# Transformer block: attention with decay, windowed pooling, gated feed-forward in Winograd products

A Trainium2 kernel in Tile, and a series of changes to it. Each change is traced through the code, then its result is given.

The kernel normalises 1024 tokens in eight 128-row blocks, runs attention for eight heads beside a pooling branch, and adds the projected result to the residual rows x2, which lie in the slots of pool xw. Each residual row then gets its second norm on ScalarE, GpSimd and VectorE, is transposed by TensorE in `turn2`, and is combined by `upper_blocks` and `lower_steps` into operand blocks for seven products per feed-forward group. Float32 operands are split into a high and a low part, and `mm3` accumulates three matmuls per term in PSUM. Raw gate and up weights and most of their sums later take over the xw slots, while the first sums and the features rotate through ten "h" slots of pool work. Tracked reads and writes and slot releases order the engines, and the list `order` chains VectorE work through `tc.issue_after(at.ins)`.

## The inputs

The reference program's inputs, by name, type and shape:

~~~text
x: float32 [1, 1024, 1024]
norm1_g: float32 [1, 1024]
w_in: float32 [1, 1024, 2056]
b_forget: float32 [1, 8]
w_pool: float32 [1, 4, 128, 128]
pool_scale: float32 [1, 512]
w_out: float32 [1, 1024, 1024]
norm2_g: float32 [1, 1024]
w_gate: float32 [1, 1024, 2816]
w_up: float32 [1, 1024, 2816]
w_down: float32 [1, 2816, 1024]
final_g: float32 [1024]
~~~

## The kernel

This version passes the check below. Parts that the changes do not touch are left out, as marked.

~~~python
from contextlib import ExitStack
import concourse.bass as bass
import concourse.tile as tile
from concourse import mybir
from concourse.masks import make_identity
from concourse._compat import with_exitstack
F32 = mybir.dt.float32
R = mybir.dt.float32r
AF = mybir.ActivationFunctionType
ALU = mybir.AluOpType
PSUM = bass.MemoryType.PSUM
DRAM = bass.MemoryType.DRAM
P = 128
S = 1024
D = 1024
NT = S // P
ND = D // P
H = 8
HD = 64
NPAIR = H // 2
AW = H * HD
F0 = 3 * AW
U0 = F0 + H
WINDOWS = (2, 4, 8, 16)
HALO = 16
D_FF = 2816
NF = D_FF // P
NG = NF // 2
EPS = 1e-6
BIG = 1e38
AUG = 4
VW = 4 * HD
def f32(ap):
    return ap.bitcast(F32)
# ... lines 35 to 51 left out
):
    nc = tc.nc
    xf, of = x[0], out[0]
    def pool(name, side="left", **kw):
        g = tc.tile_pool(name=name, bufs=1, side=side, reuse_waits="tile", **kw)
        return g
    const = ctx.enter_context(pool("const"))
    stat = ctx.enter_context(pool("stat", "right"))
    stat.tile([P, 24], F32, name="edge_right")
    ident = const.tile([P, P], F32, name="ident")
    wmask = const.tile([P, S], F32, name="wmask")
    dram = ctx.enter_context(tc.tile_pool(name="dram", bufs=1, space=DRAM))
# ... lines 64 to 66 left out
    def psum_pool(name):
        if ps_pool[0] is not None:
            ps_pool[0].__exit__(None, None, None)
        if name:
            ps_pool[0] = pool(name, space=PSUM)
            ps_pool[1] = ps_pool[0].__enter__()
    def bank(name, tag, bufs, n=1):
        shape = [P, 512] if n == 1 else [P, n, 512]
        return ps_pool[1].tile(shape, F32, tag=tag, bufs=bufs, name=name)
    neg_half = const.tile([P, 1], F32, name="neg_half")
    nc.vector.memset(neg_half, -0.5)
    first = const.tile([P, 1], F32, name="first")
    nc.scalar.activation(out=first, in_=neg_half, func=AF.Exp)
    make_identity(nc, ident)
    nc.gpsimd.memset(wmask, 0.0)
    nc.gpsimd.affine_select(
        out=wmask[:, S - P :],
        in_=wmask[:, S - P :],
        pattern=[[-1, P]],
        compare_op=ALU.is_ge,
        fill=BIG,
        base=0,
        channel_multiplier=1,
    )
    rcount = const.tile([P, HALO], F32, name="rcount")
    for t in range(HALO):
        nc.gpsimd.memset(rcount[:, t : t + 1], 1.0 / (t + 1))
    pscale = const.tile([P, len(WINDOWS)], F32, name="pscale")
    const.tile([P, 56], F32, name="edge_left")
    mixd = dram.tile([ND, P, S], F32, name="mixd")
    augd = dram.tile([H, 2 * AUG, S], F32, name="augd")
    def split(hi, lo, src, eng=nc.vector):
        nc.scalar.activation(out=hi, in_=src, func=AF.Copy)
        return eng.tensor_tensor(out=lo, in0=src, in1=f32(hi), op=ALU.subtract)
    def inv_rms(pl, ss, name):
        ms = pl.tile([P, 1], F32, tag="ms", bufs=4, name=f"ms_{name}")
        nc.gpsimd.tensor_scalar(
            out=ms, in0=ss, scalar1=1.0 / D, scalar2=EPS, op0=ALU.mult, op1=ALU.add
        )
        rstd = pl.tile([P, 1], F32, tag="rstd", bufs=4, name=f"rstd_{name}")
        nc.gpsimd.tensor_tensor(out=rstd, in0=ms, in1=neg_half, op=ALU.pow)
        return rstd
    def rms_rows(pl, src, gb, dst, name, spare=False, junk=None):
        ss = pl.tile([P, 1], F32, tag="ss", bufs=4, name=f"ss_{name}")
        nc.scalar.activation(out=dst if junk is None else junk, in_=src, func=AF.Square, accum_out=ss)
        rstd = inv_rms(pl, ss, name)
        if spare:
            nc.scalar.activation(out=dst, in_=src, func=AF.Copy, scale=rstd)
            nc.gpsimd.tensor_tensor(out=dst, in0=dst, in1=gb, op=ALU.mult)
        else:
            return nc.vector.scalar_tensor_tensor(
                out=dst, in0=src, scalar=rstd, in1=gb, op0=ALU.mult, op1=ALU.mult
            )
    def transpose_split(src, hi, lo, tt, name, tag):
        sl = slice(tt * P, (tt + 1) * P)
        for a in range(2):
            z = bank(f"tr{a}_{name}", *tag).rearrange("p (c t) -> p c t", t=P)
            for c in range(4):
                d0 = (4 * a + c) * P
                nc.tensor.transpose(z[:, c, :], src[:, d0 : d0 + P], ident)
            cs = slice(4 * a, 4 * a + 4)
            copy = nc.scalar.activation(out=hi[:, cs, sl], in_=z, func=AF.Copy)
            nc.vector.tensor_tensor(out=lo[:, cs, sl], in0=z, in1=f32(hi[:, cs, sl]), op=ALU.subtract)
            if a == 0:
                first_copy = copy
        return first_copy
    mark = {}
    def mm3(ps, lh, ll, rh, rl, start, stop, read_open=False):
        kw = dict(skip_group_check=read_open)
        nc.tensor.matmul(ps, lh, rh, start=start, stop=False, **kw)
        nc.tensor.matmul(ps, lh, rl, start=False, stop=False, **kw)
        mark["mm"] = nc.tensor.matmul(ps, ll, rh, start=False, stop=stop, **kw)
    def wsplit(pl, src, name, tags=("wh", "wl"), nb=2, eng=nc.vector):
        wr = wpool.tile([P, 1024], F32, tag="wr", bufs=2, name=f"r_{name}")
        dst = wr if len(src.shape) == 2 else wr.rearrange("p (c e) -> p c e", e=src.shape[2])
        nc.sync.dma_start(out=dst, in_=src)
        if len(tags) == 1:
            both = pl.tile([P, 2, 1024], R, tag=tags[0], bufs=nb, name=f"hl_{name}")
            wh, wl = both[:, 0, :], both[:, 1, :]
        else:
            wh = pl.tile([P, 1024], R, tag=tags[0], bufs=nb, name=f"h_{name}")
            wl = pl.tile([P, 1024], R, tag=tags[1], bufs=nb, name=f"l_{name}")
        split(wh, wl, wr, eng)
        return wh, wl
    def page_tiles(to, name):
        pl, tags, nb = to[0], to[1] if len(to) > 1 else ("wh", "wl"), to[2] if len(to) > 2 else 2
        if len(tags) == 1:
            both = pl.tile([P, 2, 1024], R, tag=tags[0], bufs=nb, name=f"hl_{name}")
            return both[:, 0, :], both[:, 1, :]
        return tuple(pl.tile([P, 1024], R, tag=t, bufs=nb, name=f"{x}_{name}") for x, t in zip("hl", tags))
    def chunk(wt, e):
        return wt.rearrange("p (c e) -> p c e", e=e)
# ... lines 159 to 161 left out
    hTh = hpool.tile([P, ND, S], R, name="hTh")
    hTl = hpool.tile([P, ND, S], R, name="hTl")
    vpool = vpool_g.__enter__()
    vt = {}
    def vtile(p):
        vt[p] = vpool.tile([P, NT, 2, 2 * HD], R, tag=("va", "vb", "vc", "va")[p], bufs=1, name=f"v{p}")
    def vsplit(ps, tt, p0):
        for k in range(2):
            src = ps[:, k * P : (k + 1) * P].rearrange("p (h e) -> p h e", e=HD)
            vh = vt[p0 + k][:, tt, :, 0:HD]
            vl = vt[p0 + k][:, tt, :, HD : 2 * HD]
            nc.scalar.activation(out=vh, in_=src, func=AF.Copy)
            nc.vector.tensor_tensor(out=vl, in0=src, in1=f32(vh), op=ALU.subtract)
    psum_pool("ps_early")
    with pool("early", "right") as ep:
        xts = {}
        def e2(name, dt=F32):
            return ep.tile([P, HALO + S], dt, tag="e2", bufs=9, name=name)
        def xload(tt):
            xts[tt] = ep.tile([P, D], F32, tag="x", bufs=4, name=f"x{tt}") if tt < 4 else e2(f"x{tt}")[:, 0:D]
            nc.sync.dma_start(out=xts[tt], in_=xf[tt * P : (tt + 1) * P, :])
        VF = VW + H
        HC = ND // 2
        xload(0)
        gb = ep.tile([P, D], F32, name="g1b")
        nc.scalar.dma_start(out=gb, in_=norm1_g[0].partition_broadcast(P))
        wvr = ep.tile([P, ND, VW], F32, name="wvr")
        wfr = ep.tile([P, ND, H], F32, name="wfr")
        wvh = ep.tile([P, ND, VF], R, name="wvh")
        wvl = ep.tile([P, ND, VF], R, name="wvl")
        for a in range(2):
            cs = slice(a * HC, (a + 1) * HC)
            nc.sync.dma_start(out=wvr[:, cs, :], in_=w_in_r[:, cs, 2 * AW : 2 * AW + VW])
            if a == 0:
                nc.sync.dma_start(out=wfr, in_=w_in_r[:, :, F0 : F0 + H])
        for tt in range(1, NT):
            xload(tt)
        junk = ep.tile([P, D], mybir.dt.bfloat16, name="junk")
        bfb = ep.tile([P, 2 * H], F32, name="bfb")[:, 0:H]
# ... lines 201 to 203 left out
        for n in range(28):
            nc.tensor.transpose(warm[:, 0:P], ident, ident)
        vtile(0)
        vtile(1)
        fl = ep.tile([P, NT, H], F32, name="fl")
        copies = []
        def v_split(*quarters):
            for q in quarters:
                cs = slice(2 * q, 2 * q + 2)
                split(wvh[:, cs, 0:VW], wvl[:, cs, 0:VW], wvr[:, cs, :])
        for tt in range(NT):
            xn = xts[tt]
            with ExitStack() as order:
                if tt >= 2:
                    order.enter_context(tc.issue_after(copies[tt - 2].ins))
                rms_rows(ep, xn, gb, xn, f"a{tt}", junk=junk)
            if tt == 0:
# ... lines 221 to 224 left out
            if tt == 0:
                with tc.issue_after(copies[0].ins):
                    v_split(2, 3)
            ts = slice(tt * P, (tt + 1) * P)
            ps = bank(f"v01_{tt}", "s", 4)
            for c in range(ND):
# ... lines 231 to 233 left out
        def ft(name):
            return ep.tile([P, NT, H], F32, name=name)
        fa, fe, fz, fz2, fs, fm = (ft(n) for n in ("fa", "fe", "fz", "fz2", "fs", "fm"))
        nc.vector.tensor_scalar(out=fa, in0=fl, scalar1=-1.0, scalar2=None, op0=ALU.mult)
        nc.vector.tensor_tensor(out=fa, in0=fa, in1=fl, op=ALU.min)
        nc.scalar.activation(out=fe, in_=fa, func=AF.Exp)
        nc.vector.tensor_scalar(out=fz2, in0=fe, scalar1=2.0, scalar2=None, op0=ALU.add)
        nc.vector.reciprocal(out=fz2, in_=fz2)
        nc.vector.tensor_tensor(out=fz, in0=fe, in1=fz2, op=ALU.mult)
        nc.vector.tensor_tensor(out=fz2, in0=fz, in1=fz, op=ALU.mult)
        nc.vector.tensor_scalar(
            out=fs, in0=fz2, scalar1=1.0 / 17, scalar2=1.0 / 15, op0=ALU.mult, op1=ALU.add
        )
        for n in range(13, 0, -2):
            nc.vector.tensor_tensor(out=fs, in0=fs, in1=fz2, op=ALU.mult)
            nc.vector.tensor_scalar(out=fs, in0=fs, scalar1=1.0 / n, scalar2=None, op0=ALU.add)
        nc.vector.tensor_tensor(out=fs, in0=fs, in1=fz, op=ALU.mult)
        nc.vector.tensor_scalar(out=fm, in0=fl, scalar1=0.0, scalar2=None, op0=ALU.min)
        nc.vector.scalar_tensor_tensor(
            out=fs, in0=fs, scalar=-2.0, in1=fm, op0=ALU.mult, op1=ALU.add
        )
        def decay():
            lfT = []
            for a in range(2):
                lfT.append(bank(f"lf{a}", "t", 4))
                for tt in range(4):
                    nc.tensor.transpose(lfT[a][0:H, tt * P : (tt + 1) * P], fs[:, 4 * a + tt, :], ident)
            def row(name, dt=F32):
                return ep.tile([P, S], dt, tag="x", bufs=4, name=name)[0:H, :]
            one, cc = row("one"), row("cc")
            zero = wmask[0:H, 0:512]
            chl = [row("chi", R), row("clo", R)]
# ... lines 266 to 278 left out
        def mix(g):
            (ph, pl), (wph, wpl) = phl[g], wps[g]
            for tb in range(2):
                ts = slice(tb * 512, (tb + 1) * 512)
                ps = bank(f"m{g}_{tb}", *(("s", 4) if g > 1 else rotate("tp", 2)))
                mm3(ps, wph, wpl, ph[:, ts], pl[:, ts], True, True)
                if g > 1:
                    mo = e2(f"mo{g}_{tb}")[:, 0:512]
                else:
                    mo = ap_.tile([P, 512], F32, tag="th", bufs=3, name=f"mo{g}_{tb}")
                nc.scalar.activation(out=mo, in_=ps, func=AF.Copy, scale=pscale[:, g : g + 1])
                nc.sync.dma_start(out=mixd[NPAIR + g, :, ts], in_=mo)
        us, pfs, phl, wps = {}, {}, {}, {}
        def group_project(g, mid=None):
            wh, wl = wsplit(wpool, w_in_r[:, :, U0 + g * P : U0 + (g + 1) * P], f"u{g}", eng=nc.gpsimd)
            wh, wl = chunk(wh, P), chunk(wl, P)
            wpr = ep.tile([P, P], F32, tag="wpr", bufs=2, name=f"wpr{g}")
            nc.sync.dma_start(out=wpr, in_=w_pool[0, g])
            wpp, nb = (ep, 2) if g > 1 else (hpool, 2)
            wps[g] = [wpp.tile([P, P], R, tag=t, bufs=nb, name=f"{t}{g}") for t in ("wph", "wpl")]
# ... lines 299 to 335 left out
        def group_split(g, tiles):
            phl[g] = [t[:, 0:S] for t in tiles]
            split(*phl[g], pfs[g][:, 0:S])
        def early_split(g):
            group_split(g, [e2(f"ph{g}", R), e2(f"pl{g}", R)])
        pf01 = vpool.tile([P, 2, S], F32, tag="vc", bufs=1, name="pf01")
# ... lines 342 to 354 left out
    def rotate(tag, n):
        turns[tag] += 1
        return f"{tag}{turns[tag] % n}", 1
# ... lines 358 to 360 left out
    def stack(name, j):
        return ap_.tile([P, S], R, tag=f"st{j}", bufs=6, name=name)
    def project(p, between=None):
# ... lines 364 to 367 left out
        for kind in range(2):
# ... lines 369 to 372 left out
            if staged:
                lows = wpool.tile([P, 2, 512], R, tag="wr", bufs=2, name=f"lo{kind}_{p}")
# ... lines 375 to 382 left out
            for tb in range(2):
# ... lines 384 to 389 left out
                hi = ap_.tile([P, 512], R, tag="hi", bufs=2, name=f"hi{kind}_{p}_{tb}")
# ... lines 391 to 431 left out
    def scores(h, i):
# ... lines 433 to 437 left out
        pr = ap_.tile([P, (2 * (i // 2) + 2) * P], F32, tag=f"pr{i // 2}", bufs=2, name=f"p{h}_{i}")
        mn = 3e38
        for n0 in range(0, n, 512):
# ... lines 441 to 444 left out
            now = ap_.tile([P, 1], F32, tag="mn", bufs=8, name=f"mn{h}_{i}_{n0}")
# ... lines 446 to 450 left out
        rs = ap_.tile([P, 1], F32, tag="rs", bufs=4, name=f"rs{h}_{i}")
        nc.scalar.activation(out=pr[:, :n], in_=pr[:, :n], func=AF.Exp, scale=-1.0, bias=mn, accum_out=rs)
        rr = ap_.tile([P, 1], F32, tag="rr", bufs=4, name=f"rr{h}_{i}")
# ... lines 454 to 458 left out
    def turn(h, sb, pc):
# ... lines 460 to 468 left out
        th = ap_.tile([P, 512], R, tag="th", bufs=3, name=f"th{h}_{sb}_{pc}")
        tl = ap_.tile([P, 512], R, tag="tl", bufs=3, name=f"tl{h}_{sb}_{pc}")
# ... lines 471 to 473 left out
    def values(h, sb, po, piece):
        p, j = divmod(h, 2)
        spans, th, tl = piece
        for s, o, first in spans:
            wd = (2 - first) * P
            for part in (th, tl):
                mark["pv"] = nc.tensor.matmul(
                    po[:, first * P : 2 * P], vt[p][:, s, j, :], part[:, o : o + wd],
                    start=(s == 0 and part is th), stop=(s == 2 * sb + 1 and part is tl),
                )
    def combine(h, sb, po):
        p, j = divmod(h, 2)
        mine = slice(j * HD, (j + 1) * HD)
        other = slice((1 - j) * HD, (2 - j) * HD)
        tmp = ap_.tile([P, 256], F32, tag="tmp", bufs=2, name=f"tmp{h}_{sb}")
        at = ap_.tile([P, 256], F32, tag="at", bufs=2, name=f"at{h}_{sb}")
        nc.scalar.activation(out=tmp[mine, :], in_=po[other, 0:256], func=AF.Copy)
        nc.vector.tensor_tensor(out=at[mine, :], in0=po[mine, 0:256], in1=tmp[mine, :], op=ALU.add)
        nc.sync.dma_start(out=mixd[p, mine, sb * 256 : (sb + 1) * 256], in_=at[mine, :])
    NSB = NT // 2
    jobs = [(h, sb) for h in range(H) for sb in range(NSB)]
    AHEAD = {0: [], 1: [], 2: [], 3: []}
# ... lines 496 to 506 left out
        def tr(pc):
            held.append(turn(h, sb, pc))
        def pv(pc):
            values(h, sb, po, held[pc])
# ... lines 511 to 524 left out
    LOOK = 1
    begun = set()
    def attend(p, fill, counts, drain=True):
# ... lines 528 to 533 left out
        for n in range(2 * NSB):
            steps = job_steps(2 * NSB * p + n)
            quota = counts[n]
            given = 0
            for k, step in enumerate(steps):
                for f in step:
                    f()
                want = quota * (k + 1) // len(steps)
                while given < want and next(fill, StopIteration) is not StopIteration:
                    given += 1
        if drain:
            for _ in fill:
                pass
    for n, _ in enumerate(project(0)):
        if n in (1, 9):
            g = 1 if n == 1 else 0
# ... lines 550 to 552 left out
    def both(*gens):
        for g in gens:
            yield from g
    attend(0, project(1), [5, 4, 4, 3, 8, 6, 6, 0])
    attend(1, both(project(2), project_v23()), [10, 7, 6, 8, 10, 8, 12, 0])
    W, VB, VC = (wpool,), (vpool, ("vb",), 1), (vpool, ("vc",), 1)
    ST0, ST1 = (ap_, ("st0", "st0"), 6), (ap_, ("st1", "st1"), 6)
    raw_pages = {}
    def raw_page(kind, c, pl, tag):
        t = raw_pages[kind, c] = pl.tile([P, 1024], F32, tag=tag, bufs=2, name=f"r_{kind}{c}")
        nc.sync.dma_start(out=t, in_=mixd[c] if kind == "mix" else w_out[0, c * P : (c + 1) * P, :])
    def split_page(kind, c, to, eng):
        pages = page_tiles(to, f"{kind}{c}")
        split(*pages, raw_pages.pop((kind, c)), eng)
        return pages
    ahead = {}
    def first_chunk():
        for kind, to in (("mix", VB), ("wo", W)):
            raw_page(kind, NPAIR, wpool, "wr")
            ahead[kind] = [split_page(kind, NPAIR, to, nc.gpsimd)]
        raw_page("mix", NPAIR + 1, wpool, "wr")
    attend(2, project(3, first_chunk), [5, 2, 1, 6, 14, 7, 7, 1])
    hpool_g.__exit__(None, None, None)
    ORDER = (0, 4, 1, 5, 2, 3, 6, 7)
    xw = ctx.enter_context(pool("xw"))
    XW = (("r1", 2), ("r0", 2), ("s1", 1), ("s2", 1), ("s3", 1), ("s4", 1))
    def xw_tile(tag, name, shape=None):
        return xw.tile(list(shape or (P, dict(XW)[tag], 1024)), F32, tag=tag, bufs=1, name=name)
    def xw_rows(order, name):
        rows, left = {}, list(order)
        for tag, n in XW:
            t = xw_tile(tag, f"{name}_{tag}")
            for k in range(n):
                rows[left.pop(0)] = t[:, k, :]
        return rows
    x2 = xw_rows([tt for a in range(NT // 2) for tt in (a, a + NT // 2)], "x2")
    junk2 = xw.tile([P, D], mybir.dt.bfloat16, name="junk2")
    x2d = [dram.tile([P, D], F32, name=f"x2d{tt}") for tt in range(NT)]
    def x2_load(tt):
        nc.sync.dma_start(out=x2[tt], in_=xf[tt * P : (tt + 1) * P, :])
    op_g = pool("outp")
    op = op_g.__enter__()
    row_banks = [("m", 2)]
    row_count = [0]
    def rows2(lhs, rhs, tt, name):
        ts = slice(tt * P, (tt + 1) * P)
        for hf in range(2):
            hs = slice(hf * 512, (hf + 1) * 512)
            ps = bank(f"{name}_{tt}_{hf}", *row_banks[row_count[0] % len(row_banks)])
            row_count[0] += 1
            for n, ((lh, ll), (rh, rl)) in enumerate(zip(lhs, rhs)):
                mm3(ps, lh[:, ts], ll[:, ts], rh[:, hs], rl[:, hs], n == 0, n == len(lhs) - 1)
            nc.vector.tensor_tensor(out=x2[tt][:, hs], in0=ps, in1=x2[tt][:, hs], op=ALU.add)
            yield
    M, O = (op, ("mh", "ml")), (op, ("oh", "ol"))
    last = {}
    def first_rows():
# ... lines 610 to 620 left out
        ]
        for n, tt in enumerate(ORDER):
            if n + 2 < NT:
                x2_load(ORDER[n + 2])
# ... lines 625 to 632 left out
    def second_rows():
        for k, (kind, c, to) in enumerate(
            (("wo", 1, O), ("mix", 1, M), ("wo", 2, O), ("mix", 2, M), ("wo", 3, W))
        ):
            raw_page(kind, c, wpool, "wr")
            last.setdefault(dict(wo="rhs", mix="lhs")[kind], []).append(split_page(kind, c, to, nc.gpsimd))
        for tt in ORDER:
            yield from rows2(second["mix"], second["wo"], tt, "o6")
    fill = both(first_rows(), second_rows())
    attend(3, fill, [3, 3, 4, 4, 4, 4, 3, 2], drain=False)
    def page(tag, name):
        return [wpool.tile([P, 1024], R, tag=t, bufs=2, name=f"{name}_{x}") for t, x in zip(tag, "hl")]
    def mix_halves(c):
        raw = vpool.tile([P, 2, 1024], F32, tag="va", bufs=1, name=f"r_mix{c}")[:, 0, :]
        hi, lo = page(("wr", "wr"), f"mix{c}")
        halves = [slice(a * 512, (a + 1) * 512) for a in range(2)]
        for hs in halves:
            nc.sync.dma_start(out=raw[:, hs], in_=mixd[c][:, hs])
        for hs in halves:
            split(hi[:, hs], lo[:, hs], raw[:, hs])
        return hi, lo
    last["lhs"].append(mix_halves(3))
    gb2 = wmask
    nc.sync.dma_start(out=gb2, in_=norm2_g[0].partition_broadcast(P))
    def last_row(tt):
        for hf, _ in enumerate(rows2(last["lhs"], last["rhs"], tt, "o2")):
            hs = slice(hf * 512, (hf + 1) * 512)
            mark["store", tt, hf] = nc.sync.dma_start(out=x2d[tt][:, hs], in_=x2[tt][:, hs])
    def norm2(tt):
        return rms_rows(stat, x2[tt], gb2, x2[tt], f"b{tt}", junk=junk2)
    with tc.issue_after(mark["pv"].ins):
        for _ in fill:
            pass
    last_row(ORDER[0])
    norm2(ORDER[0])
    late_g.__exit__(None, None, None)
    blk_g = pool("blk", "right")
    blk = blk_g.__enter__()
    KEYS = ("b11", "b21", "t2", "t3", "t1", "b22", "t4")
    IN_V = dict(b22h="va", t4h="vb", t4l="vc")
    def blk_tile(key, shape, dt, name):
        pl, tag = (vpool, IN_V[key]) if key in IN_V else (blk, key)
        return pl.tile(shape, dt, tag=tag, bufs=1, name=name)
    wgu = [w[0].rearrange("(c p) f -> p c f", p=P) for w in (w_gate, w_up)]
    BANKS = dict(zip([(c, n) for c in ("c1", "c2", "c3") for n in range(2)], ("z0", "z1", "z2", "tp0", "tp1", "po")))
    tbank = {}
    TURNS = dict(zip(ORDER, ("c3", "c2", "c1", "c3", "c1", "c2", "c3")))
    def turn2(tt):
        for a in range(2):
            at = (BANKS[TURNS[tt], a], 1) if tt != ORDER[-1] else ("m", 2)
            z = tbank[tt, a] = bank(f"tr{a}_b{tt}", *at)
            for c in range(4):
                d0 = (4 * a + c) * P
                mark["turn", tt] = nc.tensor.transpose(z[:, c * P : (c + 1) * P], x2[tt][:, d0 : d0 + P], ident)
    def place(key, a, src, eng):
        ts = slice(a * P, (a + 1) * P)
        hi, lo = (t[:, :, ts] for t in blocks[key])
        return split(hi, lo, src.rearrange("p (c t) -> p c t", t=P), eng)
    def upper_blocks(a):
        place("b11", a, tbank[a, 0], nc.vector)
        place("b21", a, tbank[a, 1], nc.vector)
        for n in range(2):
            nc.scalar.activation(out=x2[a][:, n * 512 : (n + 1) * 512], in_=tbank[a, n], func=AF.Copy)
    def lower_steps(b):
        a = b - NT // 2
        b12, b22 = tbank[b, 0], tbank[b, 1]
        t1, t4 = x2[a][:, 0:512], x2[a][:, 512:D]
        t2, t3 = x2[b][:, 0:512], x2[b][:, 512:D]
        late_row = b in ORDER[-2:]
        def sub(out, in0, in1):
            return lambda: nc.vector.tensor_tensor(out=out, in0=in0, in1=in1, op=ALU.subtract)
        def copied():
            nc.scalar.activation(out=t3, in_=b12, func=AF.Copy)
            return sub(t3, b22, t3)()
        def block(key, src, eng):
            return lambda: place(key, a, src, eng)
        return dict(
            t1=sub(t1, b12, t1), t2=sub(t2, b22, t1), t3=copied, t4=sub(t4, t4, t2),
            T1=block("t1", t1, nc.gpsimd), T2=block("t2", t2, nc.vector if late_row else nc.gpsimd),
            T3=block("t3", t3, nc.gpsimd), T4=block("t4", t4, nc.gpsimd), B=block("b22", b22, nc.vector),
        )
    def lower_blocks(b):
        steps = lower_steps(b)
        for k in ("t1", "t2", "T2", "T1", "t3", "B", "T3", "t4", "T4"):
            steps[k]()
    def turned_blocks(tt):
        (upper_blocks if tt < NT // 2 else lower_blocks)(tt)
    FIRST = ("P1", "P2", "P6", "P5", "P7", "P3", "P4")
    PRODUCTS = ("P1", "P2", "P6", "P7", "P5", "P3", "P4")
    BLOCK = dict(P1="b11", P2="b21", P6="t2", P7="t3", P5="t1", P3="b22", P4="t4")
    BANK = dict(P1="c1", P6="c1", P5="c1", P3="c1", P2="c2", P7="c3", P4="c3")
    FRESH = ("P1", "P2", "P7")
    CLOSING = ("P2", "P3", "P4")
# ... lines 726 to 728 left out
    def gu_page(name, src, raw=None):
        n = count[0]
        count[0] += 1
        hi, lo = page((("wh", "wl"), ("wh", "wl"), ("wr", "wr"))[n % 3], name)
        h2, l2 = (t.rearrange("p (g e) -> p g e", g=2) for t in (hi, lo))
        if raw:
            r = vpool.tile([P, 2, 1024], F32, tag=raw, bufs=1, name=f"r_{name}")[:, :, 0:512]
# ... lines 736 to 738 left out
        if isinstance(src, list):
            for g in range(2):
                mark["page"] = split(h2[:, g, :], l2[:, g, :], src[g])
        else:
            mark["page"] = split(h2, l2, src, nc.gpsimd if raw else nc.vector)
        return hi, lo
    def product(j, k, n, cs=range(ND // 2)):
        if k in FRESH and 0 in cs:
            banks[BANK[k], n] = bank(f"gu{j}_{k}{n}", BANKS[BANK[k], n], 1)
        ps = banks[BANK[k], n]
        bh, bl = blocks[BLOCK[k]]
        wh, wl = pages[j, k]
        for c in cs:
            ws = slice(n * 512 + c * P, n * 512 + (c + 1) * P)
            mm3(
                ps, wh[:, ws], wl[:, ws], bh[:, c, :], bl[:, c, :],
                k in FRESH and c == 0, k in CLOSING and c == ND // 2 - 1, True,
            )
# ... lines 757 to 760 left out
    def gu_raw(j, f, halves=(0, 1)):
        if 0 in halves:
            raws[j, f] = xw_tile(f"r{f if j else 1 - f}", f"r{f}_{j}")
        f0 = (2 * j + f) * P
        cs = slice(halves[0] * 4, halves[-1] * 4 + 4)
        for n in range(2):
            dst = raws[j, f][:, n, :].rearrange("p (c e) -> p c e", e=P)
            nc.sync.dma_start(out=dst[:, cs, :], in_=wgu[n][:, cs, f0 : f0 + P])
    for n, tt in enumerate(ORDER):
        if n:
            last_row(tt)
            if n < NT - 1:
                norm2(tt)
                turn2(ORDER[n - 1])
                turned_blocks(ORDER[n - 1])
    for a in range(2):
        with tc.issue_after(mark["store", ORDER[4 + a], 1].ins):
            gu_raw(0, 0, (a,))
    gu_raw(0, 1)
    op_g.__exit__(None, None, None)
    with tc.issue_after(mark["mm"].ins):
        product(0, "P1", 0)
    turn2(ORDER[-2])
    with tc.issue_after(mark["turn", ORDER[-2]].ins):
        product(0, "P1", 1)
    work_g = pool("work")
    wk = work_g.__enter__()
    hsd = {(k, j): dram.tile([P, 512], F32, name=f"hsd{k}_{j}") for k in PRODUCTS for j in range(NG)}
    def wk_tile(tag, bufs, name):
        return wk.tile([P, 512], F32, tag=tag, bufs=bufs, name=name)
    def gu_parts(j):
        r0, r1 = raws[j, 0], raws[j, 1]
        return r0[:, :, 0:512], r0[:, :, 512:1024], r1[:, :, 0:512], r1[:, :, 512:1024]
    def gu_sums(j):
        a11, a12, a21, a22 = gu_parts(j)
        s1, s2, s3, s4 = (xw_tile(f"s{i}", f"s{i}_{j}", (P, 2, 512)) for i in (1, 2, 3, 4))
        g = nc.gpsimd.tensor_tensor
        g(out=s1, in0=a21, in1=a22, op=ALU.add)
        g(out=s2, in0=s1, in1=a11, op=ALU.subtract)
        g(out=s3, in0=a11, in1=a21, op=ALU.subtract)
        g(out=s4, in0=a12, in1=s2, op=ALU.subtract)
        return dict(P1=a11, P2=a12, P6=s2, P7=s3, P5=s1, P3=s4, P4=a22)
    a11, a12, a21, a22 = gu_parts(0)
    s1, s2 = ([wk_tile("h", 10, f"s{i}_0{n}") for n in range(2)] for i in (1, 2))
    operands = {0: dict(P1=a11, P2=a12, P6=s2, P5=s1, P4=a22)}
    def first_page(k):
        pages[0, k] = gu_page(f"gu0_{k}", operands[0][k])
        return mark["page"]
    def sum1(n):
        return nc.vector.tensor_tensor(out=s1[n], in0=a21[:, n, :], in1=a22[:, n, :], op=ALU.add)
    def sum2(n):
        return nc.vector.tensor_tensor(out=s2[n], in0=s1[n], in1=a11[:, n, :], op=ALU.subtract)
    def sum3():
        s3 = operands[0]["P7"] = xw_tile("s1", "s3_0", (P, 2, 512))
        return nc.vector.tensor_tensor(out=s3, in0=a11, in1=a21, op=ALU.subtract)
    def sum4(n):
        if n == 0:
            operands[0]["P3"] = xw_tile("s2", "s4_0", (P, 2, 512))
        return nc.vector.tensor_tensor(
            out=operands[0]["P3"][:, n, :], in0=a12[:, n, :], in1=s2[n], op=ALU.subtract
        )
    def step(tt, k):
        return lambda: lower_steps(tt)[k]()
    b6, b7 = ORDER[-2:]
    order = [
        lambda: first_page("P2"), step(b6, "t1"), step(b6, "t2"), lambda: norm2(b7),
        lambda: sum1(0), lambda: sum1(1), step(b6, "T1"), lambda: turn2(b7), step(b7, "t1"), step(b7, "t2"),
        lambda: sum2(0), lambda: sum2(1), step(b6, "T2"), lambda: first_page("P6"), step(b7, "T2"), step(b7, "T1"),
        step(b6, "t3"), step(b6, "B"), step(b6, "T3"), step(b7, "t3"), step(b7, "B"), step(b7, "T3"),
        step(b6, "t4"), step(b7, "t4"), step(b6, "T4"), step(b7, "T4"),
        lambda: first_page("P5"), sum3,
    ]
    at = None
    for do in order:
        with tc.issue_after(at.ins) if at else ExitStack():
            ins = do()
        if ins is not None and ins.ins.engine == mybir.EngineType.DVE:
            at = ins
    with tc.issue_after(at.ins):
        sum4(0)
        sum4(1)
    snaps = {}
    def snap(j, key, n):
        t = snaps[j, key, n] = wk_tile("su" if key == "sU2" else "sp", 2, f"sn{j}_{key}{n}")
        nc.scalar.activation(out=t, in_=banks["c1", n], func=AF.Copy)
    spills = []
    feats = {}
    def feature(j, name, key):
        t = feats[name] = wk_tile("h", 10, f"{name}_{j}")
        if key:
            spills.append((hsd[key, j], t))
        return t
    def corner(j, name, key, src, to):
        h = feature(j, name, to)
        q = wk_tile("q", 2, f"q{name}_{j}")
        if key is None:
            nc.scalar.activation(out=q, in_=banks[src, 0], func=AF.Silu)
            nc.vector.tensor_tensor(out=h, in0=banks[src, 1], in1=q, op=ALU.mult)
        else:
            nc.vector.tensor_tensor(out=q, in0=banks[src, 0], in1=snaps.pop((j, key, 0)), op=ALU.add)
            nc.scalar.activation(out=q, in_=q, func=AF.Silu)
            nc.vector.tensor_tensor(out=h, in0=banks[src, 1], in1=snaps.pop((j, key, 1)), op=ALU.add)
            nc.gpsimd.tensor_tensor(out=h, in0=h, in1=q, op=ALU.mult)
    def feature_sum(j, name, key, a, b, op):
        t = feature(j, name, key)
        eng = nc.gpsimd if j + 1 < NG else nc.vector
        eng.tensor_tensor(out=t, in0=feats[a], in1=feats[b], op=op)
    def spill(q=nc.scalar):
        while spills:
            d, h = spills.pop(0)
            q.dma_start(out=d, in_=h)
    def h22_from(j):
        return "P5" if j else "P7"
    def after(j, k):
        if k in ("P1", "P6", "P5"):
            for n in range(2):
                snap(j, dict(P1="sP1", P6="sU2", P5="sU4")[k], n)
        if k == "P2":
            with tc.issue_after(mark["page"].ins) if j == 0 else ExitStack():
                corner(j, "h11", "sP1", "c2", "P1")
        if k == h22_from(j):
            corner(j, "h22", "sU4", "c3", "P4")
        if k == "P3":
            corner(j, "h12", None, "c1", None)
            feature_sum(j, "f1", "P5", "h12", "h22", ALU.add)
            feature_sum(j, "f2", "P6", "f1", "h11", ALU.subtract)
            feature_sum(j, "f3", "P7", "h11", "h12", ALU.subtract)
        if k == "P4":
            corner(j, "h21", "sU2", "c3", "P2")
            feature_sum(j, "f4", "P3", "h21", "f2", ALU.subtract)
    todo = [(j, k) for j in range(NG) for k in (PRODUCTS if j else FIRST)]
    for i, (j, k) in enumerate(todo):
        if i + 2 < len(todo):
            j2, k2 = todo[i + 2]
            if (j2, k2) not in pages:
                pages[j2, k2] = gu_page(f"gu{j2}_{k2}", operands[j2][k2])
            if k2 == "P3" and j2 + 1 < NG:
                gu_raw(j2 + 1, 0)
            if k2 == "P4" and j2 + 1 < NG:
                gu_raw(j2 + 1, 1)
                operands[j2 + 1] = gu_sums(j2 + 1)
        if i:
            spill()
            if i == 1:
                product(j, k, 0, (0, 1))
                with tc.issue_after(mark["turn", ORDER[-1]].ins):
                    product(j, k, 0, (2, 3))
                    product(j, k, 1)
# ... lines 909 to 915 left out
    GROUPS = ((0, 1), (2, 3, 4), (5, 6, 7), (8, 9, 10))
    ORDER2 = ("P1", "P2", "P6", "P7", "P5", "P4", "P3")
    BANK1 = ("z2", "tp0", "z0", "z1")
    BANK3 = (("m", 2), ("m", 2), ("tp1", 1), ("po", 1))
    PAGES = (("t3h", "t3l", "t1h", "t1l"), ("b22h", "b22l", "t4h", "t4l"))
    SUMS = dict(P5="b21h", P6="b21l", P7="t2h", P4="t2l")
# ... lines 922 to 924 left out
    def down_raw(b, par):
        g = GROUPS[b]
        if b == 0:
            t = blk_tile(("b11h", "b11l")[par], [P, len(g), D], F32, f"r_wd{par}_{b}")
        else:
            t = late["p"].tile([P, len(g), D], F32, tag=f"wd{par}", bufs=1, name=f"r_wd{par}_{b}")
        for i, j in enumerate(g):
            f = 2 * j + par
            nc.sync.dma_start(out=t[:, i, :], in_=w_down[0, f * P : (f + 1) * P, :])
        moving[b, ("P1", "P2")[par]] = t[:, :, 0:512]
        moving[b, ("b12", "P3")[par]] = t[:, :, 512:D]
    def down_sum(b, k):
        a0, a1 = dict(P5=("b12", "P1"), P6=("P3", "P5"), P7=("P3", "b12"), P4=("P2", "P6"))[k]
        t = blk_tile(SUMS[k], [P, len(GROUPS[b]), 512], F32, f"sum{k}_{b}")
        eng = nc.gpsimd if b == 0 or (b, k) == (1, "P5") else nc.vector
        eng.tensor_tensor(out=t, in0=moving[b, a0], in1=moving[b, a1], op=ALU.subtract)
        moving[b, k] = t
    def down_load(i):
        b, k = steps2[i]
        n = len(GROUPS[b])
        if b == 0:
            r = wpool.tile([P, n, 512], F32, tag="wr", bufs=2, name=f"r_f{i}")
        else:
            r = blk_tile(("b11l", "b11h")[i % 2], [P, n, 512], F32, f"r_f{i}")
        for m, j in enumerate(GROUPS[b]):
            nc.sync.dma_start(out=r[:, m, :], in_=hsd[k, j])
        raw2[i] = r
    def down_page(i):
        b, k = steps2[i]
        n = len(GROUPS[b])
        fh, fl, wh, wl = (blk_tile(t, [P, n, 512], R, f"d{i}_{m}") for m, t in enumerate(PAGES[i % 2]))
        split(wh, wl, moving[b, k])
        split(fh, fl, raw2.pop(i))
        stationary[i] = fh, fl, wh, wl
# ... lines 959 to 975 left out
    def sides(tt):
        return halves if tt < NT // 2 else halves[::-1]
    def final_early(tt):
        e = sides(tt)[0]
        part = early[tt] = late["p"].tile([P, 16], F32, name=f"sse{tt}")[:, 0:1]
        nc.scalar.activation(out=junk2[:, e], in_=x2[tt][:, e], func=AF.Square, accum_out=part)
        nc.gpsimd.tensor_scalar(out=part, in0=part, scalar1=D * EPS, scalar2=None, op0=ALU.add)
        nc.gpsimd.tensor_tensor(out=x2[tt][:, e], in0=x2[tt][:, e], in1=gfb[:, e], op=ALU.mult)
    def final_rms(tt):
        l = sides(tt)[1]
        ss = stat.tile([P, 1], F32, tag="ss", bufs=4, name=f"ss_c{tt}")
        nc.scalar.activation(out=junk2[:, l], in_=x2[tt][:, l], func=AF.Square, accum_out=ss)
        ms = stat.tile([P, 1], F32, tag="ms", bufs=4, name=f"ms_c{tt}")
        nc.gpsimd.tensor_scalar(
            out=ms, in0=ss, scalar1=early[tt], scalar2=1.0 / D, op0=ALU.add, op1=ALU.mult
        )
        rstds[tt] = stat.tile([P, 1], F32, tag="rstd", bufs=4, name=f"rstd_c{tt}")
        nc.gpsimd.tensor_tensor(out=rstds[tt], in0=ms, in1=neg_half, op=ALU.pow)
    def final(tt):
        rstd, row, rows = rstds[tt], x2[tt], of[tt * P : (tt + 1) * P, :]
        e, l = sides(tt)
        nc.vector.scalar_tensor_tensor(
            out=row[:, l], in0=row[:, l], scalar=rstd, in1=gfb[:, l], op0=ALU.mult, op1=ALU.mult
        )
        nc.sync.dma_start(out=rows[:, l], in_=row[:, l])
        nc.scalar.activation(out=row[:, e], in_=row[:, e], func=AF.Copy, scale=rstd)
        (nc.scalar if tt == NT // 2 - 1 else nc.sync).dma_start(out=rows[:, e], in_=row[:, e])
    ADDS = dict(P1=(0, 0), P2=(0, 0), P6=(1, 0), P7=(1, 1), P5=(1, 1), P4=(1, 0), P3=(0, 1))
# ... lines 1004 to 1049 left out
_INS = [
# ... lines 1051 to 1053 left out
_OUTS = [((1, S, D), "float32")]
def kernel(**inputs):
# ... lines 1056 to 1062 left out
    for name in _INS:
        a = _np.ascontiguousarray(inputs[name])
        arrays[f"in_{name}_dram"] = a
        args.append(
            nc.dram_tensor(f"in_{name}_dram", a.shape, _mybir.dt.from_np(a.dtype), kind="ExternalInput").ap()
        )
    for i, (shape, dtype) in enumerate(_OUTS):
        dt = _mybir.dt.from_np(_np.dtype(dtype))
        args.append(nc.dram_tensor(f"out_{i}_dram", shape, dt, kind="ExternalOutput").ap())
# ... lines 1072 to 1076 left out
~~~

## The check

Each version is built for the chip and then run in the instruction-level simulator with its race detector on. The run must end, and the outputs must be finite and agree with the reference within bounds. A version can fail by a data race (a PSUM bank conflict among them), a semaphore race, a deadlock, NaN or inf, wrong values, a read of memory that it has not written, or a refusal by the build. The simulator fills memory that was never written with NaN and refuses most reads of bytes that still belong to an earlier tile. Tile gives a tile its slot at its first write; tiles of one tag take their slots in the order in which the code first writes them, while other ready work may be reordered; a deadlock over slots is found when the kernel is built.

## Change 1, to the kernel above

~~~diff
--- before.py
+++ after.py
@@ -658,8 +658,20 @@
         for hf, _ in enumerate(rows2(last["lhs"], last["rhs"], tt, "o2")):
             hs = slice(hf * 512, (hf + 1) * 512)
             mark["store", tt, hf] = nc.sync.dma_start(out=x2d[tt][:, hs], in_=x2[tt][:, hs])
+    normed = {}
     def norm2(tt):
         return rms_rows(stat, x2[tt], gb2, x2[tt], f"b{tt}", junk=junk2)
+    def norm2_aside(tt):
+        ss = stat.tile([P, 1], F32, tag="ss", bufs=4, name=f"ss_b{tt}")
+        nc.scalar.activation(out=junk2, in_=x2[tt], func=AF.Square, accum_out=ss)
+        rstd = inv_rms(stat, ss, f"b{tt}")
+        normed[tt] = [wk_tile("h", 10, f"nx{tt}_{a}") for a in range(2)]
+        for a, t in enumerate(normed[tt]):
+            hs = slice(a * 512, (a + 1) * 512)
+            ins = nc.vector.scalar_tensor_tensor(
+                out=t, in0=x2[tt][:, hs], scalar=rstd, in1=gb2[:, hs], op0=ALU.mult, op1=ALU.mult
+            )
+        return ins
     with tc.issue_after(mark["pv"].ins):
         for _ in fill:
             pass
@@ -681,9 +693,10 @@
         for a in range(2):
             at = (BANKS[TURNS[tt], a], 1) if tt != ORDER[-1] else ("m", 2)
             z = tbank[tt, a] = bank(f"tr{a}_b{tt}", *at)
+            row = normed[tt][a] if tt in normed else x2[tt][:, a * 512 : (a + 1) * 512]
             for c in range(4):
-                d0 = (4 * a + c) * P
-                mark["turn", tt] = nc.tensor.transpose(z[:, c * P : (c + 1) * P], x2[tt][:, d0 : d0 + P], ident)
+                cs = slice(c * P, (c + 1) * P)
+                mark["turn", tt] = nc.tensor.transpose(z[:, cs], row[:, cs], ident)
     def place(key, a, src, eng):
         ts = slice(a * P, (a + 1) * P)
         hi, lo = (t[:, :, ts] for t in blocks[key])
@@ -823,12 +836,12 @@
         return lambda: lower_steps(tt)[k]()
     b6, b7 = ORDER[-2:]
     order = [
-        lambda: first_page("P2"), step(b6, "t1"), step(b6, "t2"), lambda: norm2(b7),
+        lambda: first_page("P2"), step(b6, "t1"), step(b6, "t2"), lambda: norm2_aside(b7),
         lambda: sum1(0), lambda: sum1(1), step(b6, "T1"), lambda: turn2(b7), step(b7, "t1"), step(b7, "t2"),
-        lambda: sum2(0), lambda: sum2(1), step(b6, "T2"), lambda: first_page("P6"), step(b7, "T2"), step(b7, "T1"),
-        step(b6, "t3"), step(b6, "B"), step(b6, "T3"), step(b7, "t3"), step(b7, "B"), step(b7, "T3"),
+        lambda: sum2(0), lambda: sum2(1), step(b6, "T2"), lambda: first_page("P6"), step(b7, "T2"),
+        lambda: first_page("P5"), step(b7, "T1"),
+        step(b6, "t3"), step(b6, "B"), step(b6, "T3"), step(b7, "t3"), step(b7, "B"), step(b7, "T3"), sum3,
         step(b6, "t4"), step(b7, "t4"), step(b6, "T4"), step(b7, "T4"),
-        lambda: first_page("P5"), sum3,
     ]
     at = None
     for do in order:
~~~

The change writes row b7's second norm into two new "h" tiles that turn2 transposes, and moves first_page("P5") and sum3 earlier in order. Two things are to be checked: whether turn2(b7) reads exactly the halves that norm2_aside wrote, and whether every access to the earlier holder of the xw slot "s1" can finish before sum3 first writes s3_0 at its new position.

`norm2_aside(b7)` fills `normed[7][0]` from columns 0:512 of `x2[7]` and `normed[7][1]` from columns 512:1024. `turn2(b7)` finds 7 in `normed`, picks `normed[tt][a]` for each a, and transposes four pieces `row[:, cs]`, 4 × 128 = 512 columns. These are the halves that were written, so this place holds.

`xw_rows` deals rows 0, 4 to "r1", 1, 5 to "r0", then 2, 6, 3, 7 to "s1" through "s4", so the single slot of "s1" holds row 2. For b6 = 6, `lower_steps` has a = 2 and t4 is `x2[a][:, 512:D]`. `step(b6, "t4")` reads and writes it and `step(b6, "T4")` reads it; both now stand after `sum3`.

`sum3` returns a VectorE instruction, so the loop makes it `at`, and `tc.issue_after(at.ins)` queues t4 behind it. `sum3` waits for the one "s1" slot, the slot's release waits for t4 and T4, T4 waits for t4, and t4 waits for `sum3`. The build deadlocks.

Verdict: it deadlocks.

Result: the version deadlocked.

~~~text
DeadlockException: Deadlock detected!
Tile r_wd0_0_7862 (needed by I-7863, InstDMACopy from kernel.py::946) is waiting for a slot of tag 'b11h' of pool 'blk' (bufs=1); all of that tag's slots are held by b11h_4462.
Tile r_wd1_0_7868 (needed by I-7869, InstDMACopy from kernel.py::946) is waiting for a slot of tag 'b11l' of pool 'blk' (bufs=1); all of that tag's slots are held by b11l_4463.
Tile r1_1_5112 (needed by I-5113, InstDMACopy from kernel.py::781) is waiting for a slot of tag 'r1' of pool 'xw' (bufs=1); all of that tag's slots are held by r0_0_4800.
Tile r0_1_5077 (needed by I-5078, InstDMACopy from kernel.py::781) is waiting for a slot of tag 'r0' of pool 'xw' (bufs=1); all of that tag's slots are held by r1_0_4805.
[cut]
~~~

## Change 2, to the kernel above

~~~diff
--- before.py
+++ after.py
@@ -658,8 +658,20 @@
         for hf, _ in enumerate(rows2(last["lhs"], last["rhs"], tt, "o2")):
             hs = slice(hf * 512, (hf + 1) * 512)
             mark["store", tt, hf] = nc.sync.dma_start(out=x2d[tt][:, hs], in_=x2[tt][:, hs])
+    normed = {}
     def norm2(tt):
         return rms_rows(stat, x2[tt], gb2, x2[tt], f"b{tt}", junk=junk2)
+    def norm2_aside(tt):
+        ss = stat.tile([P, 1], F32, tag="ss", bufs=4, name=f"ss_b{tt}")
+        nc.scalar.activation(out=junk2, in_=x2[tt], func=AF.Square, accum_out=ss)
+        rstd = inv_rms(stat, ss, f"b{tt}")
+        normed[tt] = [wk_tile("h", 10, f"nx{tt}_{a}") for a in range(2)]
+        for a, t in enumerate(normed[tt]):
+            hs = slice(a * 512, (a + 1) * 512)
+            ins = nc.vector.scalar_tensor_tensor(
+                out=t, in0=x2[tt][:, hs], scalar=rstd, in1=gb2[:, hs], op0=ALU.mult, op1=ALU.mult
+            )
+        return ins
     with tc.issue_after(mark["pv"].ins):
         for _ in fill:
             pass
@@ -823,12 +835,12 @@
         return lambda: lower_steps(tt)[k]()
     b6, b7 = ORDER[-2:]
     order = [
-        lambda: first_page("P2"), step(b6, "t1"), step(b6, "t2"), lambda: norm2(b7),
+        lambda: first_page("P2"), step(b6, "t1"), step(b6, "t2"), lambda: norm2_aside(b7),
         lambda: sum1(0), lambda: sum1(1), step(b6, "T1"), lambda: turn2(b7), step(b7, "t1"), step(b7, "t2"),
-        lambda: sum2(0), lambda: sum2(1), step(b6, "T2"), lambda: first_page("P6"), step(b7, "T2"), step(b7, "T1"),
-        step(b6, "t3"), step(b6, "B"), step(b6, "T3"), step(b7, "t3"), step(b7, "B"), step(b7, "T3"),
+        lambda: sum2(0), lambda: sum2(1), step(b6, "T2"), lambda: first_page("P6"), step(b7, "T2"),
+        lambda: first_page("P5"), step(b7, "T1"),
+        step(b6, "t3"), step(b6, "B"), step(b6, "T3"), step(b7, "t3"), step(b7, "B"), step(b7, "T3"), sum3,
         step(b6, "t4"), step(b7, "t4"), step(b6, "T4"), step(b7, "T4"),
-        lambda: first_page("P5"), sum3,
     ]
     at = None
     for do in order:
~~~

The change makes norm2_aside write row b7's second norm into two "h" tiles, leaves turn2 as it was, and moves first_page("P5") and sum3 earlier in order. Two things are to be checked: whether the row that turn2(b7) transposes is the normalised one, and whether every access to the earlier holder of the xw slot "s1" can finish before sum3 writes s3_0.

`turn2` transposes `x2[tt][:, d0 : d0 + P]` for every row. The main loop calls `norm2(tt)` only for `n < NT - 1`, so row 7 is left to `norm2_aside(b7)`, which puts its product into `normed[tt]` and only reads `x2[tt]`. `turn2(b7)` therefore takes the unnormalised residual row. That is a fault of values, visible only in a run, and the build comes before any run.

`xw_rows` gives "s1", a tag with one slot, to row 2, the fifth of 0, 4, 1, 5, 2, 6, 3, 7. `lower_steps(6)` has a = 2, so `t4=sub(t4, t4, t2)` rewrites `x2[2][:, 512:D]` and T4 reads it. In the new `order`, `sum3` stands before both.

`s3_0` needs that slot, which is freed only after row 2's every access, t4 and T4 included. The loop sets `at` to `sum3`, and `tc.issue_after(at.ins)` holds t4 behind it on VectorE. Thus `sum3` waits for the slot, the slot for t4, and t4 for `sum3`: a deadlock at the build.

Verdict: it deadlocks.

Result: the version deadlocked.

~~~text
DeadlockException: Deadlock detected!
Tile r_wd0_0_7862 (needed by I-7863, InstDMACopy from kernel.py::945) is waiting for a slot of tag 'b11h' of pool 'blk' (bufs=1); all of that tag's slots are held by b11h_4462.
Tile r_wd1_0_7868 (needed by I-7869, InstDMACopy from kernel.py::945) is waiting for a slot of tag 'b11l' of pool 'blk' (bufs=1); all of that tag's slots are held by b11l_4463.
Tile r1_1_5112 (needed by I-5113, InstDMACopy from kernel.py::780) is waiting for a slot of tag 'r1' of pool 'xw' (bufs=1); all of that tag's slots are held by r0_0_4800.
Tile r0_1_5077 (needed by I-5078, InstDMACopy from kernel.py::780) is waiting for a slot of tag 'r0' of pool 'xw' (bufs=1); all of that tag's slots are held by r1_0_4805.
[cut]
~~~

## Change 3, to the kernel above

~~~diff
--- before.py
+++ after.py
@@ -658,8 +658,20 @@
         for hf, _ in enumerate(rows2(last["lhs"], last["rhs"], tt, "o2")):
             hs = slice(hf * 512, (hf + 1) * 512)
             mark["store", tt, hf] = nc.sync.dma_start(out=x2d[tt][:, hs], in_=x2[tt][:, hs])
+    normed = {}
     def norm2(tt):
         return rms_rows(stat, x2[tt], gb2, x2[tt], f"b{tt}", junk=junk2)
+    def norm2_aside(tt):
+        ss = stat.tile([P, 1], F32, tag="ss", bufs=4, name=f"ss_b{tt}")
+        nc.scalar.activation(out=junk2, in_=x2[tt], func=AF.Square, accum_out=ss)
+        rstd = inv_rms(stat, ss, f"b{tt}")
+        normed[tt] = [wk_tile("h", 10, f"nx{tt}_{a}") for a in range(2)]
+        for a, t in enumerate(normed[tt]):
+            hs = slice(a * 512, (a + 1) * 512)
+            ins = nc.vector.scalar_tensor_tensor(
+                out=t, in0=x2[tt][:, hs], scalar=rstd, in1=gb2[:, hs], op0=ALU.mult, op1=ALU.mult
+            )
+        return ins
     with tc.issue_after(mark["pv"].ins):
         for _ in fill:
             pass
@@ -681,9 +693,10 @@
         for a in range(2):
             at = (BANKS[TURNS[tt], a], 1) if tt != ORDER[-1] else ("m", 2)
             z = tbank[tt, a] = bank(f"tr{a}_b{tt}", *at)
+            row = normed[tt][a] if tt in normed else x2[tt][:, a * 512 : (a + 1) * 512]
             for c in range(4):
-                d0 = (4 * a + c) * P
-                mark["turn", tt] = nc.tensor.transpose(z[:, c * P : (c + 1) * P], x2[tt][:, d0 : d0 + P], ident)
+                cs = slice(c * P, (c + 1) * P)
+                mark["turn", tt] = nc.tensor.transpose(z[:, cs], row[:, cs], ident)
     def place(key, a, src, eng):
         ts = slice(a * P, (a + 1) * P)
         hi, lo = (t[:, :, ts] for t in blocks[key])
@@ -811,8 +824,10 @@
     def sum2(n):
         return nc.vector.tensor_tensor(out=s2[n], in0=s1[n], in1=a11[:, n, :], op=ALU.subtract)
     def sum3():
-        s3 = operands[0]["P7"] = xw_tile("s1", "s3_0", (P, 2, 512))
-        return nc.vector.tensor_tensor(out=s3, in0=a11, in1=a21, op=ALU.subtract)
+        s3 = operands[0]["P7"] = [wk_tile("h", 10, f"s3_0{n}") for n in range(2)]
+        for n in range(2):
+            ins = nc.vector.tensor_tensor(out=s3[n], in0=a11[:, n, :], in1=a21[:, n, :], op=ALU.subtract)
+        return ins
     def sum4(n):
         if n == 0:
             operands[0]["P3"] = xw_tile("s2", "s4_0", (P, 2, 512))
@@ -823,12 +838,12 @@
         return lambda: lower_steps(tt)[k]()
     b6, b7 = ORDER[-2:]
     order = [
-        lambda: first_page("P2"), step(b6, "t1"), step(b6, "t2"), lambda: norm2(b7),
+        lambda: first_page("P2"), step(b6, "t1"), step(b6, "t2"), lambda: norm2_aside(b7),
         lambda: sum1(0), lambda: sum1(1), step(b6, "T1"), lambda: turn2(b7), step(b7, "t1"), step(b7, "t2"),
-        lambda: sum2(0), lambda: sum2(1), step(b6, "T2"), lambda: first_page("P6"), step(b7, "T2"), step(b7, "T1"),
-        step(b6, "t3"), step(b6, "B"), step(b6, "T3"), step(b7, "t3"), step(b7, "B"), step(b7, "T3"),
+        lambda: sum2(0), lambda: sum2(1), step(b6, "T2"), lambda: first_page("P6"), step(b7, "T2"),
+        lambda: first_page("P5"), step(b7, "T1"),
+        step(b6, "t3"), step(b6, "B"), step(b6, "T3"), step(b7, "t3"), step(b7, "B"), step(b7, "T3"), sum3,
         step(b6, "t4"), step(b7, "t4"), step(b6, "T4"), step(b7, "T4"),
-        lambda: first_page("P5"), sum3,
     ]
     at = None
     for do in order:
~~~

The change puts row b7's second norm and both halves of s3_0 into "h" tiles, lets turn2 read the former, and moves first_page("P5") and sum3 earlier. Two things are to be checked: whether sum3 writes only slots whose earlier holders need nothing queued behind it, and whether each later feature gets an "h" slot whose last reader does not wait on that feature.

Tag "h" has ten slots. In order of first write, `norm2_aside` takes two, `sum1` two and `sum2` two, so the halves of `s3_0` are the seventh and eighth tiles and follow no earlier "h" tile. `sum3` reads a11 and a21, which `sum1` and `sum2` have already read. `step(b6, "t4")` queues behind it, but `sum3` needs nothing from t4. Row 2's slot "s1" is next taken by `gu_sums` in the main loop, after T4. `turn2` reads `normed[7][a]`, and `gu_page` accepts the list. Page P5 takes the slots of page P1, three pages earlier in the `n % 3` rotation, and P1's products are traced before `order`.

`h11` and `h22` of group 0 take slots nine and ten. Its other six features match the six tiles read by `turn2(b7)`, `sum2`, `first_page("P5")`, `first_page("P6")` and `sum4`, all traced before the main loop. The `s3_0` halves are read by page P7, made at i = 2, before group 1.

From then on each group has eight features. For group 1's first two the tiles ten back are the `s3_0` halves; otherwise the tile ten back belongs to an earlier group, whose `feature_sum` reads and `spill` stores precede the new feature. No last reader waits on its successor.

Verdict: it passes the check.

Result: the version passed the check.

## Change 4, on top of change 3

~~~diff
--- before.py
+++ after.py
@@ -693,10 +693,9 @@
         for a in range(2):
             at = (BANKS[TURNS[tt], a], 1) if tt != ORDER[-1] else ("m", 2)
             z = tbank[tt, a] = bank(f"tr{a}_b{tt}", *at)
-            row = normed[tt][a] if tt in normed else x2[tt][:, a * 512 : (a + 1) * 512]
             for c in range(4):
-                cs = slice(c * P, (c + 1) * P)
-                mark["turn", tt] = nc.tensor.transpose(z[:, cs], row[:, cs], ident)
+                d0 = (4 * a + c) * P
+                mark["turn", tt] = nc.tensor.transpose(z[:, c * P : (c + 1) * P], x2[tt][:, d0 : d0 + P], ident)
     def place(key, a, src, eng):
         ts = slice(a * P, (a + 1) * P)
         hi, lo = (t[:, :, ts] for t in blocks[key])
~~~

The change makes turn2 take every row, b7 included, from x2 again, while norm2_aside still writes its result into the two "h" tiles in normed. Two things are to be checked: whether x2[b7] holds the normalised row when turn2(b7) transposes it, and whether the "h" slots of the nx tiles are released in time for the tiles that follow them.

Rows reach x2 through `rows2`, which writes `out=x2[tt][:, hs]` as PSUM plus residual. In the loop over `ORDER`, `norm2(tt)` is called for `n < NT - 1`, which covers rows 4, 1, 5, 2, 3 and 6, and row 0 is normed earlier. Row 7 is left to `norm2_aside(b7)`. Its `scalar_tensor_tensor` has `out=t`, a tile in `normed[7]`; its other writes go to `junk2` and to small tiles of pool stat, so none goes to `x2[7]`. `turn2(b7)` now transposes `x2[tt][:, d0 : d0 + P]`, so it sends the row without `rstd` and without `gb2` into `tbank[7, a]`.

The two nx tiles are the first of ten "h" slots. Each is written once, and six tiles of `sum1`, `sum2` and `sum3` follow, eight in all, so no slot is short here. With no reader left, both nx tiles can be released once they are written, before h12 and f1 of group 0, the eleventh and twelfth tiles.

From `tbank[7, a]`, `lower_steps(7)` builds its blocks through t1, t2, t3, t4 and `place("b22", ...)`. Gate and up values of tokens 896 to 1023 are therefore computed from the unnormalised residual and then pass the nonlinear Silu. The data is finite, nothing waits wrongly, and those output rows are wrong.

Verdict: it gives wrong values.

Result: the version gave wrong values.

~~~text
output 0 (1, 1024, 1024): relative error 6.803e-02 (under 2e-2 is asked for); farthest at (0, 976, 336): -0.5694726705551147 for -1.5216636657714844
~~~

## Change 5, on top of change 3

~~~diff
--- before.py
+++ after.py
@@ -95,8 +95,9 @@
     const.tile([P, 56], F32, name="edge_left")
     mixd = dram.tile([ND, P, S], F32, name="mixd")
     augd = dram.tile([H, 2 * AUG, S], F32, name="augd")
+    mark = {}
     def split(hi, lo, src, eng=nc.vector):
-        nc.scalar.activation(out=hi, in_=src, func=AF.Copy)
+        mark["hi"] = nc.scalar.activation(out=hi, in_=src, func=AF.Copy)
         return eng.tensor_tensor(out=lo, in0=src, in1=f32(hi), op=ALU.subtract)
     def inv_rms(pl, ss, name):
         ms = pl.tile([P, 1], F32, tag="ms", bufs=4, name=f"ms_{name}")
@@ -130,7 +131,6 @@
             if a == 0:
                 first_copy = copy
         return first_copy
-    mark = {}
     def mm3(ps, lh, ll, rh, rl, start, stop, read_open=False):
         kw = dict(skip_group_check=read_open)
         nc.tensor.matmul(ps, lh, rh, start=start, stop=False, **kw)
@@ -824,10 +824,8 @@
     def sum2(n):
         return nc.vector.tensor_tensor(out=s2[n], in0=s1[n], in1=a11[:, n, :], op=ALU.subtract)
     def sum3():
-        s3 = operands[0]["P7"] = [wk_tile("h", 10, f"s3_0{n}") for n in range(2)]
-        for n in range(2):
-            ins = nc.vector.tensor_tensor(out=s3[n], in0=a11[:, n, :], in1=a21[:, n, :], op=ALU.subtract)
-        return ins
+        s3 = operands[0]["P7"] = xw_tile("s1", "s3_0", (P, 2, 512))
+        return nc.vector.tensor_tensor(out=s3, in0=a11, in1=a21, op=ALU.subtract)
     def sum4(n):
         if n == 0:
             operands[0]["P3"] = xw_tile("s2", "s4_0", (P, 2, 512))
@@ -836,12 +834,17 @@
         )
     def step(tt, k):
         return lambda: lower_steps(tt)[k]()
+    def behind(do):
+        def run():
+            with tc.issue_after(mark["hi"].ins):
+                return do()
+        return run
     b6, b7 = ORDER[-2:]
     order = [
         lambda: first_page("P2"), step(b6, "t1"), step(b6, "t2"), lambda: norm2_aside(b7),
-        lambda: sum1(0), lambda: sum1(1), step(b6, "T1"), lambda: turn2(b7), step(b7, "t1"), step(b7, "t2"),
-        lambda: sum2(0), lambda: sum2(1), step(b6, "T2"), lambda: first_page("P6"), step(b7, "T2"),
-        lambda: first_page("P5"), step(b7, "T1"),
+        lambda: sum1(0), lambda: sum1(1), lambda: turn2(b7), step(b7, "t1"), step(b7, "t2"),
+        lambda: sum2(0), lambda: sum2(1), step(b6, "T2"), lambda: first_page("P6"),
+        behind(step(b6, "T1")), behind(step(b7, "T1")), step(b7, "T2"), lambda: first_page("P5"),
         step(b6, "t3"), step(b6, "B"), step(b6, "T3"), step(b7, "t3"), step(b7, "B"), step(b7, "T3"), sum3,
         step(b6, "t4"), step(b7, "t4"), step(b6, "T4"), step(b7, "T4"),
     ]
~~~

The change returns s3_0 to the xw tag "s1", records each split's activation in mark["hi"], and puts both T1 steps right after first_page("P6"), each behind the activation then marked. Two things are to be checked: whether the activation named by mark["hi"] can always run before the T1 work placed behind it, and whether every access to the earlier holder of slot "s1" can finish before sum3 writes it.

`behind` reads `mark["hi"]` when its step runs. Before b6's T1 stands `first_page("P6")`, whose source `s2` is a list, so the mark is the ScalarE activation of its second half. It needs `sum2(1)`, and `sum2` uses nothing from T1. For b7's T1 the mark is b6's own T1 activation, which needs the earlier `step(b6, "t1")` and its queue place, and nothing of b7's T1. The GpSimd subtracts sit on another engine and get no edge. This place holds.

`xw_rows` puts row 2 into "s1", one slot. `lower_steps(6)` has a = 2, so `step(b6, "t4")` reads and writes `x2[2][:, 512:D]` and `step(b6, "T4")` reads it. `sum3`, whose `s3_0` is again an "s1" tile, stands before both.

The slot is freed only after all of row 2's accesses. The loop makes `sum3` its `at`, so `tc.issue_after(at.ins)` queues t4 behind it on VectorE. `sum3` waits for the slot, the slot waits for t4 and T4, T4 waits for t4, and t4 waits for `sum3`. The build deadlocks.

Verdict: it deadlocks.

Result: the version deadlocked.

~~~text
DeadlockException: Deadlock detected!
Tile r_wd0_0_7862 (needed by I-7863, InstDMACopy from kernel.py::951) is waiting for a slot of tag 'b11h' of pool 'blk' (bufs=1); all of that tag's slots are held by b11h_4462.
Tile r_wd1_0_7868 (needed by I-7869, InstDMACopy from kernel.py::951) is waiting for a slot of tag 'b11l' of pool 'blk' (bufs=1); all of that tag's slots are held by b11l_4463.
Tile r1_1_5112 (needed by I-5113, InstDMACopy from kernel.py::781) is waiting for a slot of tag 'r1' of pool 'xw' (bufs=1); all of that tag's slots are held by r0_0_4800.
Tile r0_1_5077 (needed by I-5078, InstDMACopy from kernel.py::781) is waiting for a slot of tag 'r0' of pool 'xw' (bufs=1); all of that tag's slots are held by r1_0_4805.
[cut]
~~~
